# A change to a kernel

A Trainium2 kernel in Tile. Each change is traced through the code before it is run; then its result is given, and at the end why.

## The inputs

From the reference program:

~~~python
D_MODEL = 1024
BATCH = 1
SEQ = 2048
DEPTH = 2
N_MIXERS = 2
EPS = 1e-6
SSM_EXPAND = 2
SSM_D_INNER = SSM_EXPAND * D_MODEL
SSM_HEAD_DIM = 64
SSM_HEADS = SSM_D_INNER // SSM_HEAD_DIM
SSM_GROUPS = 8
SSM_HEADS_PER_GROUP = SSM_HEADS // SSM_GROUPS
SSM_STATE = 128
SSM_CONV = 4
SSM_CHUNK = 128
SSM_BC_DIM = SSM_GROUPS * SSM_STATE
SSM_CONV_DIM = SSM_D_INNER + 2 * SSM_BC_DIM
SSM_IN_DIM = SSM_D_INNER + SSM_CONV_DIM + SSM_HEADS
ATT_HEAD_DIM = 64
ATT_Q_HEADS = D_MODEL // ATT_HEAD_DIM
ATT_KV_HEADS = 4
ATT_GQA = ATT_Q_HEADS // ATT_KV_HEADS
ATT_WIDTH = ATT_Q_HEADS * ATT_HEAD_DIM
ATT_KV_WIDTH = ATT_KV_HEADS * ATT_HEAD_DIM
ATT_IN_DIM = 2 * ATT_WIDTH + 2 * ATT_KV_WIDTH
WINDOW = 128
ATT_BLOCK = 128
ROPE_THETA = 500000.0
ROPE_DIM = ATT_HEAD_DIM // 4
N_SSM_LAYERS = (DEPTH + 1) // 2
N_ATT_LAYERS = DEPTH // 2
kernel_name = "hybrid_ssd_swa_sink_trunk"
_drawn_inputs = setup_inputs
def setup_inputs(seed: int = 0) -> dict:
    key = jax.random.key(seed)
    ks = jax.random.split(key, 16)
    f32 = jnp.float32
    nS, nA = N_SSM_LAYERS, N_ATT_LAYERS
    x = jax.random.normal(ks[0], (BATCH, SEQ, D_MODEL), f32)
    positions = jnp.broadcast_to(jnp.arange(SEQ, dtype=jnp.int32), (BATCH, SEQ))
    pre_norm = 1.0 + 0.1 * jax.random.normal(ks[1], (DEPTH, D_MODEL), f32)
    post_norm = 1.0 + 0.1 * jax.random.normal(ks[2], (DEPTH, D_MODEL), f32)
    ssm_w_in = jax.random.normal(ks[3], (nS, D_MODEL, SSM_IN_DIM), f32) * D_MODEL ** -0.5
    ssm_conv_w = jax.random.normal(ks[4], (nS, SSM_CONV, SSM_CONV_DIM), f32) * SSM_CONV ** -0.5
    ssm_conv_b = 0.02 * jax.random.normal(ks[5], (nS, SSM_CONV_DIM), f32)
    dt0 = jnp.exp(jax.random.uniform(ks[6], (nS, SSM_HEADS), f32)
                  * (np.log(0.1) - np.log(0.001)) + np.log(0.001)).astype(f32)
    ssm_dt_bias = dt0 + jnp.log(-jnp.expm1(-dt0))
    ssm_a_log = jnp.log(jax.random.uniform(ks[7], (nS, SSM_HEADS), f32, 1.0, 16.0))
    ssm_d = 1.0 + 0.1 * jax.random.normal(ks[8], (nS, SSM_HEADS), f32)
    ssm_gate_norm = 1.0 + 0.1 * jax.random.normal(ks[9], (nS, SSM_D_INNER), f32)
    ssm_w_out = jax.random.normal(ks[10], (nS, SSM_D_INNER, D_MODEL), f32) * SSM_D_INNER ** -0.5
    att_w_in = jax.random.normal(ks[11], (nA, D_MODEL, ATT_IN_DIM), f32) * D_MODEL ** -0.5
    att_sinks = 0.5 * jax.random.normal(ks[12], (nA, ATT_Q_HEADS), f32)
    att_w_out = jax.random.normal(ks[13], (nA, ATT_WIDTH, D_MODEL), f32) * ATT_WIDTH ** -0.5
    return {"x": x, "positions": positions, "pre_norm": pre_norm, "post_norm": post_norm,
            "ssm_w_in": ssm_w_in, "ssm_conv_w": ssm_conv_w, "ssm_conv_b": ssm_conv_b,
            "ssm_dt_bias": ssm_dt_bias, "ssm_a_log": ssm_a_log, "ssm_d": ssm_d,
            "ssm_gate_norm": ssm_gate_norm, "ssm_w_out": ssm_w_out,
            "att_w_in": att_w_in, "att_sinks": att_sinks, "att_w_out": att_w_out}
def setup_inputs(seed=0):
    import zlib
    import numpy as np
    out = dict(_drawn_inputs(seed))
    spreads = {}
    factors = {'att_sinks': 8.0}
    for name, (base, spread) in spreads.items():
        noise = np.random.default_rng([zlib.crc32(name.encode()), seed]).standard_normal(out[name].shape)
        drawn = base * np.exp(spread * noise) if base else spread * noise
        out[name] = __import__('jax').numpy.asarray(drawn.astype(out[name].dtype))
    for name, factor in factors.items():
        out[name] = (out[name] * factor).astype(out[name].dtype)
    return out
~~~

## The kernel

This version passes the check below. Parts that the changes do not touch are left out, as marked.

~~~python
import math
from contextlib import ExitStack
import numpy as np
import concourse.bass as bass
import concourse.tile as tile
from concourse import mybir
from concourse._compat import with_exitstack
from concourse.masks import make_identity
F32 = mybir.dt.float32
F32R = mybir.dt.float32r
I32 = mybir.dt.int32
U32 = mybir.dt.uint32
AF = mybir.ActivationFunctionType
ALU = mybir.AluOpType
AX = mybir.AxisListType
PSUM = bass.MemoryType.PSUM
DRAM = bass.MemoryType.DRAM
P = 128
T = 2048
D = 1024
KD = D // P
DI = 2048
NG = 8
NH = 32
BLK = 512
EPS = 1e-6
XOFF = DI
BOFF = 2 * DI
COFF = 2 * DI + 1024
DTOFF = 2 * DI + 2048
QW = 1024
KVW = 256
AIN = 2560
def drain(g):
    for _ in g:
        pass
def interleave(main, cost, side, n_side):
    done, at = 0, 0.0
    for w in main:
        at += w
        want = min(n_side, int(at * n_side / cost))
        while done < want:
            next(side, None)
            done += 1
    drain(side)
class Trunk:
    def __init__(self, tc, io, out):
        self.tc = tc
        self.nc = tc.nc
        self.io = io
        self.out = out
    def consts(self, pool):
        nc = self.nc
        self.ident = pool.tile([P, P], F32, name="ident")
        make_identity(nc, self.ident)
        self.identr = pool.tile([P, P], F32R, name="identr")
        nc.vector.tensor_copy(self.identr, self.ident)
        self.ones = pool.tile([P, P], F32, name="ones")
        nc.gpsimd.memset(self.ones, 1.0)
        self.triu = pool.tile([P, P], F32, name="triu")
        nc.gpsimd.affine_select(self.triu, self.ones, pattern=[[1, P]], compare_op=ALU.is_ge,
                                fill=0.0, base=0, channel_multiplier=-1)
        self.mhalf = pool.tile([P, 1], F32, name="mhalf")
        nc.vector.memset(self.mhalf, -0.5)
    def rsqrt(self, out, ss, scale, eps, eng_scale=None):
        nc = self.nc
        nc.vector.tensor_scalar(out, ss, scale, eps, ALU.mult, ALU.add)
        nc.gpsimd.tensor_tensor(out, out, self.mhalf, ALU.pow)
    def mm3(self, ps, sh, sl, mh, ml, first, last):
        nc = self.nc
        nc.tensor.matmul(ps, sh, mh, start=first, stop=False)
        nc.tensor.matmul(ps, sh, ml, start=False, stop=False)
        nc.tensor.matmul(ps, sl, mh, start=False, stop=last)
    def prep(self, src, b, wn, hs, rss=None):
        nc = self.nc
        hi = self.big.tile([P, KD, BLK], F32R, tag="big", name="hi")
        lo = self.big.tile([P, KD, BLK], F32R, tag="big", name="lo")
        hs.append((hi, lo))
        n = BLK // P
        xts, rs = [], []
        def load(i):
            if i < n:
                xt = self.px.tile([P, D], F32, tag="px", name="xt")
                nc.sync.dma_start(xt, src[b * BLK + i * P:b * BLK + (i + 1) * P, :])
                xts.append(xt)
        def stats(i):
            if i >= n:
                return
            if rss is not None:
                rs.append(rss[:, 4 * b + i:4 * b + i + 1])
                return
            ss = self.sm.tile([P, 1], F32, tag="pss", name="ss", bufs=4)
            nc.scalar.activation(self.junk, xts[i], AF.Square, accum_out=ss)
            rs.append(self.sm.tile([P, 1], F32, tag="prs", name="rs", bufs=4))
            self.rsqrt(rs[i], ss, 1.0 / D, EPS)
        load(0)
        wn = wn() if callable(wn) else wn
        load(1)
        load(2)
        yield 0.0
        stats(0)
        for i in range(n):
            load(i + 3)
            stats(i + 1)
            xt = xts[i]
            nc.vector.scalar_tensor_tensor(xt, xt, rs[i], wn, ALU.mult, ALU.mult)
            for h in range(2):
                pool = self.pp if h else self.tp
                pt = pool.tile([P, 4, P], F32, tag="pj" if h else "tr", name="pt")
                for k in range(4):
                    nc.tensor.transpose(pt[:, k, :], xt[:, (4 * h + k) * P:(4 * h + k + 1) * P], self.ident)
                hv = hi[:, 4 * h:4 * h + 4, i * P:(i + 1) * P]
                lv = lo[:, 4 * h:4 * h + 4, i * P:(i + 1) * P]
                nc.scalar.activation(hv, pt, AF.Copy)
                nc.vector.tensor_tensor(lv, pt, hv.bitcast(F32), ALU.subtract)
            yield 0.0
    def split_w(self, src, cols):
        nc = self.nc
        kt = src.shape[0] // P
        raw = self.wp.tile([P, kt, cols], F32, tag="wr", name="wraw")
        nc.sync.dma_start(raw, src.rearrange("(k p) c -> p k c", p=P))
        hi = self.wp.tile([P, kt, cols], F32R, tag="wh", name="whi")
        nc.scalar.activation(hi, raw, AF.Copy)
        lo = self.wp.tile([P, kt, cols], F32R, tag="wl", name="wlo")
        nc.gpsimd.tensor_tensor(lo, raw, hi.bitcast(F32), ALU.subtract)
        return hi, lo
    def rope_tables(self, wp):
        nc = self.nc
        NT = T // P
        pi = wp.tile([NT, P], I32, name="posi")
        nc.sync.dma_start(pi, self.io["positions"][0].rearrange("(i p) -> i p", p=P))
        pf = wp.tile([NT, P], F32, name="posf")
        nc.vector.tensor_copy(pf, pi)
        pt = self.tp.tile([P, NT], F32, tag="tr", name="pt")
        nc.tensor.transpose(pt, pf, self.ident[0:NT, 0:NT])
        ang = wp.tile([P, NT, 8], F32, name="ang")
# ... lines 137 to 139 left out
        n = wp.tile([P, NT, 8], F32, name="rn")
# ... lines 141 to 143 left out
        nh = wp.tile([P, NT, 8], F32, name="rnh")
# ... lines 145 to 167 left out
    def out_load(self, ws, pool, tag, w_out, k0, nk, scale):
        nc = self.nc
        raws = []
        def load(j):
            if j < nk:
                raws.append(self.px.tile([P, D], F32, tag="px", name="oraw"))
                nc.sync.dma_start(raws[j], w_out[(k0 + j) * P:(k0 + j + 1) * P, :])
# ... lines 175 to 177 left out
        for j in range(nk):
            load(j + 2)
            if j % 4 == 0:
                hi = pool.tile([P, 4, D], F32R, tag=tag, name="oh")
                lo = pool.tile([P, 4, D], F32R, tag=tag, name="ol")
# ... lines 183 to 188 left out
    def out_piece(self, st, ws, src, i, k0, nk, kt, gated):
        nc = self.nc
        ts = slice(i * P, (i + 1) * P)
        yr = self.wp.tile([P, nk, P], F32, tag="wr", name="yr")
        nc.sync.dma_start(yr, src[k0 * P:(k0 + nk) * P, ts].rearrange("(k p) t -> p k t", p=P))
        yh = self.wp.tile([P, nk, P], F32R, tag="wh", name="yh")
        nc.scalar.activation(yh, yr, AF.Copy)
        yl = self.wp.tile([P, nk, P], F32R, tag="wl", name="yl")
        nc.gpsimd.tensor_tensor(yl, yr, yh.bitcast(F32), ALU.subtract)
        if gated:
            nc.scalar.activation(yr, yr, AF.Square, scale=0.5)
            red = self.sm.tile([P, P], F32, tag="red", name="red", bufs=3)
# ... lines 201 to 205 left out
        if k0 == 0:
            st["u"] = [self.pp.tile([P, 512], F32, tag="pj", name="u") for _ in range(2)]
# ... lines 208 to 215 left out
    def out_finish(self, st, i, xin, xout, pw, gated, rs=None):
        nc = self.nc
        ts = slice(i * P, (i + 1) * P)
        def small(name):
            return self.sm.tile([P, 1], F32, tag=name, name=name, bufs=2)
        xt = self.px.tile([P, D], F32, tag="px", name="xt")
        nc.sync.dma_start(xt, xin[ts, :])
        s2 = self.sm.tile([P, 2], F32, tag="s2", name="s2", bufs=2)
# ... lines 224 to 228 left out
        if gated:
            sy = self.tp.tile([P, 1], F32, tag="tr", name="sy")
# ... lines 231 to 239 left out
        v = self.px.tile([P, D], F32, tag="px", name="v")
# ... lines 241 to 249 left out
    def att(self, ctx, x1, oT, wn, rs1, hs0, wout, sts):
        nc, io = self.nc, self.io
        w_in = io["att_w_in"][0]
        KO, VO, GO = QW, QW + KVW, QW + 2 * KVW
        if True:
# ... lines 255 to 258 left out
            nsink = cp.tile([P, 16], F32, name="nsink")
            nc.sync.dma_start(nsink, io["att_sinks"][0].partition_broadcast(P))
            nc.vector.tensor_scalar(nsink, nsink, -1.0, None, ALU.mult)
            tril = cp.tile([P, P], F32, name="tril")
            nc.gpsimd.affine_select(tril, self.ones, pattern=[[-1, P]], compare_op=ALU.is_ge,
                                    fill=0.0, base=0, channel_multiplier=1)
            mprev = cp.tile([P, P], F32, name="mprev")
            nc.vector.tensor_tensor(mprev, self.ones, self.triu, ALU.subtract)
            tmask = tril.bitcast(U32).unsqueeze(1).to_broadcast([P, 2, P])
            ksave = [cp.tile([P, 2, P], F32R, name=f"ksave{n}") for n in range(4)]
            vsave = [cp.tile([P, 64], F32, name=f"vsave{n}") for n in range(4)]
            NS = 64
            S = [dict() for _ in range(NS)]
            gates = {}
            hss = {}
            def load_qkv(kv):
                ws = []
                for k in range(KD):
                    raw = wp.tile([P, 384], F32, tag="qr", name="qr", bufs=4)
# ... lines 278 to 281 left out
                    hi = wp.tile([P, 384], F32R, tag="qh", name="qh", bufs=10)
                    nc.scalar.activation(hi, raw, AF.Copy)
                    lo = wp.tile([P, 384], F32R, tag="ql", name="ql", bufs=10)
# ... lines 285 to 287 left out
            def gate_mm(kv, s, hs, wg):
                zz = ap.tile([P, 2, BLK], F32, tag="zz", name="zz")
                gates[kv, s] = zz
                hi, lo = hs[s]
                for c in range(2):
                    wh, wl = wg[c]
                    ps = self.pp.tile([P, BLK], F32, tag="pj", name="ps")
                    for k in range(KD):
                        self.mm3(ps, wh[:, k, :], wl[:, k, :], hi[:, k, :], lo[:, k, :], k == 0, k == KD - 1)
                        yield 0.65
                    nc.scalar.activation(zz[:, c, :], ps, AF.Tanh, scale=0.5)
                    nc.vector.scalar_tensor_tensor(zz[:, c, :], zz[:, c, :], 1.0, ps, ALU.add, ALU.mult)
            def proj(n, ws, hs):
# ... lines 301 to 303 left out
                ps = self.pp.tile([P, 6, 64], F32, tag="pj", name="ps")
# ... lines 305 to 310 left out
                qf = ap.tile([P, 5, 64], F32, tag="qf", name="qf")
                nc.scalar.activation(qf[:, :, 16:64], ps[:, 0:5, 16:64], AF.Copy)
                vt = vsave[kv] if (hf == 0 and i == 7) else ap.tile([P, 64], F32, tag="vt", name="vt", bufs=6)
                nc.vector.tensor_copy(vt, ps[:, 5, :])
                ti = 8 * hf + i
                m1 = ap.tile([P, 5, 16], F32, tag="m1", name="m1")
                m2 = ap.tile([P, 5, 16], F32, tag="m2", name="m2")
                def bc(t, a, b):
                    return t[:, ti, a:b].unsqueeze(1).to_broadcast([P, 5, b - a])
                nc.vector.tensor_tensor(m1, ps[:, 0:5, 0:16], bc(self.cs2, 0, 16), ALU.mult)
                nc.vector.tensor_tensor(m2[:, :, 0:8], ps[:, 0:5, 8:16], bc(self.sn2, 0, 8), ALU.mult)
                nc.vector.tensor_tensor(m2[:, :, 8:16], ps[:, 0:5, 0:8], bc(self.sn2, 8, 16), ALU.mult)
                nc.vector.tensor_tensor(qf[:, :, 0:16], m1, m2, ALU.add)
                qs = ap.tile([P, 4, 2, 64], F32R, tag="qs", name="qs")
                nc.scalar.activation(qs[:, :, 0, :], qf[:, 0:4, :], AF.Copy)
                nc.gpsimd.tensor_tensor(qs[:, :, 1, :], qf[:, 0:4, :], qs[:, :, 0, :].bitcast(F32), ALU.subtract)
                ks = ap.tile([P, 2, 2, 64], F32R, tag="ks", name="ks")
# ... lines 328 to 331 left out
            def stage_a(n):
                hf, kv, i = n // 32, n // 8 % 4, n % 8
                qs, ks = S[n]["qs"], S[n]["ks"]
                tq = self.tp.tile([P, 4, P], F32, tag="tr", name="tq")
                for r in range(4):
                    nc.tensor.transpose(tq[:, r, :].bitcast(F32R), qs[:, r].rearrange("p a b -> p (a b)"), self.identr)
                qT = ap.tile([P, 4, P], F32R, tag="qT", name="qT")
                nc.scalar.activation(qT, tq, AF.Copy)
                tk = self.pp.tile([P, 2, P], F32, tag="pj", name="tk")
                for v in range(2):
                    nc.tensor.transpose(tk[:, v, :].bitcast(F32R), ks[:, v].rearrange("p a b -> p (a b)"), self.identr)
                if i == 0:
                    kk = ap.tile([P, 2, 2 * P], F32R, tag="kk", name="kk", bufs=3)
# ... lines 345 to 349 left out
                if i < 7:
                    k2 = ap.tile([P, 2, 2 * P], F32R, tag="kk", name="kk", bufs=3)
# ... lines 352 to 356 left out
            def stage_b(n):
                hf, kv, i = n // 32, n // 8 % 4, n % 8
                first = hf == 0 and i == 0
                qT, kk = S[n]["qT"], S[n]["kk"]
                s = ap.tile([P, 4, P], F32, tag="s", name="s")
                a = P if first else 0
                if first:
                    nc.vector.memset(s, -1e30)
                for r2 in range(2):
                    sc = cpp.tile([P, 2, 2 * P], F32, tag="sc", name="sc", bufs=2)
                    for e in range(2):
                        for v in range(2):
                            nc.tensor.matmul(sc[:, e, a:], qT[:, 2 * r2 + e, :], kk[:, v, a:],
                                             start=v == 0, stop=v == 1)
                    sv = s[:, 2 * r2:2 * r2 + 2, :]
                    if not first:
                        nc.scalar.activation(sv, sc[:, :, 0:P], AF.Copy)
                    nc.vector.copy_predicated(sv, tmask, sc[:, :, P:2 * P])
                mx = ap.tile([P, 4], F32, tag="mx", name="mx")
                nc.vector.reduce_max(mx, s, axis=AX.X)
                nm = ap.tile([P, 4], F32, tag="nm", name="nm")
                ns = nsink[:, 4 * kv:4 * kv + 4]
                nc.vector.scalar_tensor_tensor(nm, mx, -0.125, ns, ALU.mult, ALU.min)
                es = ap.tile([P, 4], F32, tag="es", name="es")
                nc.vector.tensor_tensor(es, nm, ns, ALU.subtract)
                nc.scalar.activation(es, es, AF.Exp)
                ds = ap.tile([P, 4], F32, tag="ds", name="ds")
# ... lines 384 to 390 left out
            def stage_c(n):
                hf, kv, i = n // 32, n // 8 % 4, n % 8
                p = S[n]["p"]
                tt = self.tp.tile([P, 4, P], F32, tag="tr", name="tt")
                for r in range(4):
                    nc.tensor.transpose(tt[:, r, :], p[:, r, :], self.ident)
                pc = ap.tile([P, 4, P], F32, tag="pc", name="pc")
                nc.vector.tensor_tensor(pc, tt, self.triu.unsqueeze(1).to_broadcast([P, 4, P]), ALU.mult)
                pp = None
                if not (hf == 0 and i == 0):
                    pp = ap.tile([P, 4, P], F32, tag="pp", name="pp")
                    nc.vector.tensor_tensor(pp, tt, mprev.unsqueeze(1).to_broadcast([P, 4, P]), ALU.mult)
                S[n].update(pc=pc, pp=pp)
            def stage_d(n):
                hf, kv, i = n // 32, n // 8 % 4, n % 8
                pc, pp, vt = S[n]["pc"], S[n]["pp"], S[n]["vt"]
                ot = cpp.tile([P, 2, P], F32, tag="o", name="ot")
                vp = None
                if pp is not None:
                    vp = S[n - 1]["vt"] if i else vsave[kv]
                pv = pc.rearrange("p (a e) i -> p e a i", e=2)
                for e in range(2):
                    nc.tensor.matmul(ot[64 * e:64 * e + 64], vt, pv[:, e], start=True, stop=pp is None)
                if pp is not None:
                    pv = pp.rearrange("p (a e) i -> p e a i", e=2)
                    for e in range(2):
                        nc.tensor.matmul(ot[64 * e:64 * e + 64], vp, pv[:, e], start=False, stop=True)
                if i % 2 == 0:
                    og = ap.tile([P, 2, 2 * P], F32, tag="og", name="og")
                    S[n]["og"] = og
                else:
                    og = S[n - 1]["og"]
                zz = gates[kv, i // 4]
                nc.vector.tensor_tensor(og[:, :, (i % 2) * P:(i % 2) * P + P], ot,
                                        zz[:, :, (i % 4) * P:(i % 4) * P + P], ALU.mult)
                if i % 2 == 1:
                    t0 = (8 * hf + i - 1) * P
                    nc.sync.dma_start(
                        oT[256 * kv:256 * kv + 256, t0:t0 + 2 * P].rearrange("(a p) t -> p a t", p=P), og)
            def lagged(f, n):
                if 0 <= n < NS:
                    f(n)
            gate = iter(())
            head = iter(())
            hs = hs0
            for n in range(NS + 3):
                pr = iter(())
                if n < NS:
                    hf, kv, i = n // 32, n // 8 % 4, n % 8
                    if n == 28:
                        hs2 = []
                        pre = self.prep(x1, 2, wn, hs2, rs1)
                        next(pre)
                    if 28 <= n < 32:
                        next(pre)
                    if n == 32:
                        drain(pre)
                        hs = hs2
                    if n % 32 == 0:
                        pre = self.prep(x1, 2 * hf + 1, wn, hs, rs1)
                        next(pre)
                    if i == 0:
                        wg = [self.split_w(w_in[:, GO + 256 * kv + P * c:GO + 256 * kv + P * c + P], P)
                              for c in range(2)]
                        ws = load_qkv(kv)
                    if i % 4 == 0:
                        drain(gate)
                        gate = gate_mm(kv, i // 4, hs, wg)
                        if n % 32 == 0:
                            drain(gate)
                    if n % 32 < 4:
                        next(pre)
                    pr = proj(n, ws, hs)
                if n == NS - 4:
                    drain(self.out_load(wout, self.big, "big", io["att_w_out"][0], 0, 4, lambda k: 0.5))
                if n == NS:
                    drain(self.out_load(wout, self.big, "big", io["att_w_out"][0], 4, 4, lambda k: 0.5))
                    def heads():
                        for j in range(2):
                            yield from self.out_piece(sts[j], wout, oT, j, 0, 4, KD, False)
                    head = heads()
                def part(last=False):
                    next(pr, None)
                    next(gate, None)
                    next(head, None)
                    if n % 4 != 3:
                        next(gate, None) if not last else None
                    if last:
                        drain(pr)
                part()
                lagged(stage_c, n - 3)
# ... lines 482 to 487 left out
                if n % 4 == 2:
                    drain(gate)
            drain(head)
    def ssm_consts(self, pool):
        nc, io = self.nc, self.io
        def bcast(ap, n, name):
            t = pool.tile([P, n], F32, name=name)
            nc.sync.dma_start(t, ap.partition_broadcast(P))
            return t
        self.abc = bcast(io["ssm_a_log"][0], NH, "abc")
        nc.scalar.activation(self.abc, self.abc, AF.Exp)
        nc.vector.tensor_scalar(self.abc, self.abc, -1.0, None, ALU.mult)
        self.dtb = bcast(io["ssm_dt_bias"][0], NH, "dtb")
        d = bcast(io["ssm_d"][0], NH, "dall")
        self.dch = pool.tile([P, NH // 2], F32, name="dch")
        d2 = d.rearrange("p (t two) -> p t two", two=2)
        nc.vector.tensor_copy(self.dch[0:64], d2[0:64, :, 0])
        nc.vector.tensor_copy(self.dch[64:P], d2[64:P, :, 1])
        self.cw = pool.tile([P, 4, 32], F32, name="cw")
        self.cb = pool.tile([P, 32], F32, name="cb")
        rows = self.px.tile([P, 8, P], F32, tag="px", name="rows")
        rw, rb, rg = rows[:, 0, :], rows[0:32, 1, :], rows[0:16, 2, :]
        nc.sync.dma_start(rw, io["ssm_conv_w"][0].rearrange("k (t p) -> (k t) p", p=P))
        nc.sync.dma_start(rb, io["ssm_conv_b"][0].rearrange("(t p) -> t p", p=P))
        pt = self.tp.tile([P, P], F32, tag="tr", name="pt")
        nc.tensor.transpose(pt, rw, self.ident)
        nc.vector.tensor_scalar(self.cw.rearrange("p k t -> p (k t)"), pt, 0.5, None, ALU.mult)
        pt = self.tp.tile([P, 32], F32, tag="tr", name="pt")
        nc.tensor.transpose(pt, rb, self.ident[0:32, 0:32])
        nc.vector.tensor_scalar(self.cb, pt, 0.5, None, ALU.mult)
        nc.sync.dma_start(rg, io["ssm_gate_norm"][0].rearrange("(t p) -> t p", p=P))
        pt = self.tp.tile([P, 16], F32, tag="tr", name="pt")
        nc.tensor.transpose(pt, rg, self.ident[0:16, 0:16])
        nc.vector.tensor_scalar(self.gn, pt, 0.5, None, ALU.mult)
        self.halo = pool.tile([P, 32, 3], F32, name="halo")
        self.hsave = [pool.tile([P, 256], F32, name=f"hsave{g}") for g in range(NG)]
    def dt_proj(self, pool, hs, tabs, atd):
        nc, io = self.nc, self.io
        raw = self.wp.tile([P, KD, NH], F32, tag="wr", name="dtraw")
        nc.sync.dma_start(raw, io["ssm_w_in"][0][:, DTOFF:DTOFF + NH].rearrange("(k p) c -> p k c", p=P))
        ws = self.wp.tile([P, KD, 2, NH], F32R, tag="wh", name="dtw")
        nc.scalar.activation(ws[:, :, 0, :], raw, AF.Copy)
        nc.gpsimd.tensor_tensor(ws[:, :, 1, :], raw, ws[:, :, 0, :].bitcast(F32), ALU.subtract)
        tps = self.tp.tile([P, 8, 2, NH], F32, tag="tr", name="tps")
        for s in range(2):
            ps = self.pp.tile([2 * NH, BLK], F32, tag="pj", name="ps")
            for k in range(KD):
                for m, h in enumerate(hs[s]):
                    nc.tensor.matmul(ps, ws[:, k, :, :].rearrange("p a h -> p (a h)"), h[:, k, :],
                                     start=k == 0 and m == 0, stop=k == KD - 1 and m == 1)
            cm = self.px.tile([P, D], F32, tag="px", name="cm")[0:2 * NH, 0:BLK]
            nc.vector.tensor_copy(cm, ps)
            for c in range(4):
                nc.tensor.transpose(tps[:, 4 * s + c, :, :].rearrange("p a h -> p (a h)"),
                                    cm[:, c * P:(c + 1) * P], self.ident[0:2 * NH, 0:2 * NH])
        tmp = self.px.tile([P, 4, 256], F32, tag="px", name="tmp")
        v = tmp[:, 0, :].rearrange("p (c h) -> p c h", h=NH)
# ... lines 545 to 551 left out
        nc.vector.tensor_scalar(s, u, 2.0, None, ALU.add)
        yield
        nc.vector.reciprocal(s, s)
        yield
        nc.vector.tensor_tensor(s, s, u, ALU.mult)
        q = tmp[:, 3, :]
# ... lines 558 to 561 left out
        for c in cs[1:]:
            yield
            nc.vector.scalar_tensor_tensor(r, r, c, q, ALU.add, ALU.mult)
        nc.vector.scalar_tensor_tensor(r, r, 2.0, s, ALU.add, ALU.mult)
        yield "tables"
        dt = pool.tile([P, 8, NH], F32, tag="dt", name="dt", bufs=1)
        dtf = dt.rearrange("p c h -> p (c h)")
# ... lines 569 to 571 left out
        acp = self.pp.tile([P, 256], F32, tag="pj", name="acp")
        nc.tensor.matmul(acp, self.triu, vf, start=True, stop=True)
        acs = pool.tile([P, 8, NH], F32, tag="acs", name="acs", bufs=1)
        acsf = acs.rearrange("p c h -> p (c h)")
        nc.vector.tensor_copy(acsf, acp)
        tot = self.pp.tile([P, 256], F32, tag="pj", name="tot")
        nc.tensor.matmul(tot, self.ones, vf, start=True, stop=True)
        cd = pool.tile([P, 8, NH], F32, tag="cd", name="cd", bufs=1)
        nc.scalar.activation(cd.rearrange("p c h -> p (c h)"), tot, AF.Exp)
        w2 = pool.tile([P, 8, NH], F32, tag="w2", name="w2", bufs=1)
# ... lines 582 to 586 left out
        a4 = self.px.tile([P, 4, 64], F32, tag="px", name="a4")
        nc.vector.tensor_copy(a4, acs.rearrange("p c (g r) -> p r (c g)", r=4))
        tps = self.pp.tile([64, 4, P], F32, tag="pj", name="tps")
        for r in range(4):
            nc.tensor.transpose(tps[:, r, :], a4[:, r, :], self.ident)
        at = self.px.tile([P, D], F32, tag="px", name="at")[0:64, 0:512]
        nc.vector.tensor_copy(at, tps.rearrange("p r l -> p (r l)"))
        nc.sync.dma_start(atd, at)
        tabs.update(dt=dt, acs=acs, cd=cd, w2=w2, atd=atd)
    def ssm_proj(self, ap, hs, hf, g, res, preps, dtg, tail, start):
        nc = self.nc
        w_in = self.io["ssm_w_in"][0]
        plan = {"B": (BOFF + g * P, 16 + g), "C": (COFF + g * P, 24 + g),
                "x0": (XOFF + 2 * g * P, 2 * g), "x1": (XOFF + (2 * g + 1) * P, 2 * g + 1),
                "z0": (2 * g * P, None), "z1": ((2 * g + 1) * P, None)}
        order = [(n, s) for n in plan for s in range(2)]
        if preps:
            yield from preps[0]
            order[0:4] = [("B", 0), ("C", 0), ("B", 1), ("C", 1)]
        if tail:
            order[8:12] = [("z0", 0), ("z1", 0), ("z0", 1), ("z1", 1)]
        ws = {}
        dt_done = False
        for at, (name, s) in enumerate(order):
            if preps and 0 < at < 2:
                for _ in range(2):
                    yield next(preps[1])
            if preps and at == 2:
                yield from preps[1]
            col, ct = plan[name]
            if s == 0:
                ws[name] = self.split_w(w_in[:, col:col + P], P)
            wh, wl = ws[name]
            if at == 0 and preps:
                next(preps[1])
            hi, lo = hs[s]
            ps = self.pp.tile([P, BLK], F32, tag="pj", name="ps")
            for k in range(KD):
                self.mm3(ps, wh[:, k, :], wl[:, k, :], hi[:, k, :], lo[:, k, :], k == 0, k == KD - 1)
                if k % 2 == 1:
                    yield 1.3
                    if tail and at > 9:
                        next(tail, None)
                    if dtg and at > 4 and not dt_done:
                        dt_done = next(dtg, None) == "tables"
            if start and at == 0:
                start()
            if ct is None:
                zz = ap.tile([P, BLK], F32, tag=name, name="zz", bufs=3)
                nc.scalar.activation(zz, ps, AF.Tanh, scale=0.5)
                nc.vector.scalar_tensor_tensor(zz, zz, 1.0, ps, ALU.add, ALU.mult)
                res[name, s] = zz
                continue
            raw = ap.tile([P, 3 + BLK], F32, tag="raw", name="raw", bufs=2)
            if hf == 0 and s == 0:
                nc.vector.memset(raw[:, 0:3], 0.0)
            else:
                nc.vector.tensor_copy(raw[:, 0:3], self.halo[:, ct, :])
            nc.scalar.activation(raw[:, 3:3 + BLK], ps, AF.Copy)
            if not (hf == 1 and s == 1):
                nc.vector.tensor_copy(self.halo[:, ct, :], raw[:, BLK:BLK + 3])
            acc = ap.tile([P, BLK], F32, tag="cacc", name="acc", bufs=2)
            nc.scalar.activation(acc, ps, AF.Identity, bias=self.cb[:, ct:ct + 1],
                                 scale=self.cw[:, 3, ct:ct + 1])
            for j in range(3):
                nc.vector.scalar_tensor_tensor(acc, raw[:, j:j + BLK], self.cw[:, j, ct:ct + 1],
                                               acc, ALU.mult, ALU.add)
            sx = ap.tile([P, BLK], F32, tag=name, name="sx", bufs=4 if name in ("B", "C") else 3)
# ... lines 655 to 657 left out
    def ssm_scan(self, sp, yp, tabs, hf, g, res, yT):
        nc = self.nc
        dt, acs, cd, w2, atd = (tabs[k] for k in ("dt", "acs", "cd", "w2", "atd"))
        hprev = self.hsave[g] if hf else None
        ysb = None
        abs_ = []
        def load(c):
            ab = sp.tile([P, 4, P], F32, tag="ab", name="ab")
            j = c * 8 + g
            nc.sync.dma_start(ab.rearrange("p r l -> p (r l)"), atd[j].partition_broadcast(P))
            abs_.append(ab)
        def stage1(c):
            ab = abs_[c]
# ... lines 671 to 673 left out
            pt = (yp.tile([P, 4, P], F32, tag="y", name="pt", bufs=2) if c % 2
                  else self.tp.tile([P, 4, P], F32, tag="tr", name="pt"))
            nc.tensor.transpose(pt[:, 0, :], x0[:, sl], self.ident)
            nc.tensor.transpose(pt[:, 1, :], x1[:, sl], self.ident)
            nc.tensor.transpose(pt[:, 2, :], Bt[:, sl], self.ident)
            nc.tensor.matmul(pt[:, 3, :], Bt[:, sl], Ct[:, sl], start=True, stop=True)
            xv = pt[:, 0:2, :].rearrange("p a (h d) -> p (a h) d", d=64)
            xd = sp.tile([P, 4, 64], F32, tag="xd", name="xd")
            hb = dt[:, c, 4 * g:4 * g + 4].unsqueeze(2).to_broadcast([P, 4, 64])
            nc.vector.tensor_tensor(xd, xv, hb, ALU.mult)
            xw = sp.tile([P, 4, 64], F32, tag="xw", name="xw", bufs=1)
# ... lines 685 to 687 left out
            xh = sp.tile([P, 256], F32R, tag="xh", name="xh")
            nc.scalar.activation(xh, xf, AF.Copy)
            xl = sp.tile([P, 256], F32R, tag="xl", name="xl")
            nc.gpsimd.tensor_tensor(xl, xf, xh.bitcast(F32), ALU.subtract)
            bh = sp.tile([P, P], F32R, tag="bh", name="bh")
            nc.scalar.activation(bh, pt[:, 2, :], AF.Copy)
            bl = sp.tile([P, P], F32R, tag="bl", name="bl")
            nc.vector.tensor_tensor(bl, pt[:, 2, :], bh.bitcast(F32), ALU.subtract)
            cbm = sp.tile([P, P], F32, tag="cbm", name="cbm")
            nc.vector.tensor_tensor(cbm, pt[:, 3, :], self.triu, ALU.mult)
            dec = sp.tile([P, 4, P], F32, tag="dec", name="dec")
            for r in range(4):
                nc.scalar.activation(dec[:, r, :], ab[:, r, :], AF.Relu, scale=-1.0,
                                     bias=acs[:, c, 4 * g + r:4 * g + r + 1])
            ce = None
            if not (hf == 0 and c == 0):
                ce = ab
                nc.scalar.activation(ce, ab, AF.Exp)
                nc.gpsimd.tensor_tensor(ce, ce, Ct[:, sl].unsqueeze(1).to_broadcast([P, 4, P]), ALU.mult)
            nc.scalar.activation(dec, dec, AF.Exp, scale=-1.0)
            nc.vector.tensor_tensor(dec, dec, cbm.unsqueeze(1).to_broadcast([P, 4, P]), ALU.mult)
            return xd, (bh, bl, xh, xl), dec, ce
        def stage2(c, st, hprev, ysb):
            s, o = divmod(c, 4)
            sl = slice(o * P, (o + 1) * P)
            xd, bx, dec, ce = st
            sps = yp.tile([P, 256], F32, tag="st", name="sps")
            self.mm3(sps, *bx, True, True)
            hn = self.hsave[g] if (hf == 0 and c == 7) else sp.tile([P, 256], F32, tag="hst", name="hn")
            if hprev is None:
                nc.vector.tensor_copy(hn, sps)
            elif not (hf == 1 and c == 7):
                hb = cd[:, c, 4 * g:4 * g + 4].unsqueeze(2).to_broadcast([P, 4, 64])
                hd = sp.tile([P, 4, 64], F32, tag="hd", name="hd", bufs=1)
                nc.gpsimd.tensor_tensor(hd, hprev.rearrange("p (h d) -> p h d", d=64), hb, ALU.mult)
                nc.vector.tensor_tensor(hn, hd.rearrange("p h d -> p (h d)"), sps, ALU.add)
            yt = yp.tile([P, 2, P], F32, tag="y", name="yt", bufs=2)
            for pr in range(2):
                for e in range(2):
                    r = 2 * pr + e
                    nc.tensor.matmul(yt[64 * e:64 * e + 64, pr, :], xd[:, r, :], dec[:, r, :],
                                     start=True, stop=ce is None)
                if ce is not None:
                    for e in range(2):
                        r = 2 * pr + e
                        nc.tensor.matmul(yt[64 * e:64 * e + 64, pr, :], hprev[:, 64 * r:64 * r + 64], ce[:, r, :],
                                         start=False, stop=True)
            for pr in range(2):
# ... lines 736 to 739 left out
                nc.gpsimd.tensor_tensor(yv, yv, res[f"z{pr}", s][:, sl], ALU.mult)
            return hn
        load(0)
        load(1)
        st = stage1(0)
        yield
        for c in range(8):
            s, o = divmod(c, 4)
            if o % 2 == 0:
                ysb = sp.tile([P, 2, 2 * P], F32, tag="ysb", name="ysb")
            nxt = stage1(c + 1) if c < 7 else None
            yield
            hprev = stage2(c, st, hprev, ysb)
            if c < 6:
                load(c + 2)
            st = nxt
            if o % 2 == 1:
                t0 = (8 * hf + c - 1) * P
                nc.sync.dma_start(
                    yT[2 * g * P:(2 * g + 2) * P, t0:t0 + 2 * P].rearrange("(a p) t -> p a t", p=P), ysb)
            yield
    def pool(self, ctx, name, bufs=1, **kw):
        return ctx.enter_context(self.tc.tile_pool(name=name, bufs=bufs, reuse_waits="tile", **kw))
    def bcast(self, pool, ap, **kw):
        t = pool.tile([P, D], F32, name="bc", **kw)
        self.nc.sync.dma_start(t, ap.partition_broadcast(P))
        return t
    def run(self, ctx):
        tc, nc, io = self.tc, self.nc, self.io
        dp = ctx.enter_context(tc.tile_pool(name="scratch", bufs=1, space=DRAM))
        yT = dp.tile([DI, T], F32, name="yT")
        x1 = dp.tile([T, D], F32, name="x1")
        atds = [dp.tile([64, 512], F32, name=f"atd{hf}") for hf in range(2)]
        oT = dp.tile([D, T], F32, name="oT")
        x = io["x"][0]
        cp = self.pool(ctx, "consts")
        self.big = self.pool(ctx, "big", 4)
        self.px = self.pool(ctx, "px", 5)
        self.wp = self.pool(ctx, "wp", 2)
        self.sm = self.pool(ctx, "sm", 2)
        self.pp = self.pool(ctx, "pp", 4, space=PSUM)
        self.tp = self.pool(ctx, "tp", 1, space=PSUM)
        self.consts(cp)
        self.junk = cp.tile([P, D], mybir.dt.bfloat16, name="junk")
        self.gn = cp.tile([P, 16], F32, name="gn")
        self.cs2 = cp.tile([P, T // P, 16], F32, name="cs2")
        self.sn2 = cp.tile([P, T // P, 16], F32, name="sn2")
        with ExitStack() as actx:
            ac = self.pool(actx, "a_c")
            ap = self.pool(actx, "a_a", 2)
            sp = self.pool(actx, "a_s", 2)
            yp = self.pool(actx, "a_p", 1, space=PSUM)
            side = iter(())
            def wn():
                return self.bcast(cp, io["pre_norm"][0], tag="wn")
            w_out = io["ssm_w_out"][0]
            sts = [dict() for _ in range(T // P)]
            ws, hnext = [], []
            pieces = [self.out_piece(sts[i], ws, yT, i, 0, 8, 16, True) for i in range(2)]
            def scale(k):
                return self.gn[:, k:k + 1]
            load = self.out_load(ws, self.big, "big", w_out, 0, 8, scale)
            def first(scan):
                next(load)
                next(pieces[0])
                yield
                for _ in range(4):
                    next(scan)
                    yield
                    next(load)
                    yield
                for _ in range(3):
                    next(scan)
                    yield
            for hf in range(2):
                tabs = {}
                hs, hnext = hnext, []
                for g in range(NG):
                    res = {}
                    preps, dtg, tail = None, None, None
                    if g == 0:
                        preps = [self.prep(x, s, wn, hs) if hf == 0 and s == 0 else iter(()) if s == 0
                                 else self.prep(x, 2 * hf + s, wn, hs) for s in range(2)]
                        dtg = self.dt_proj(ac, hs, tabs, atds[hf])
                    if hf == 0 and g == 0:
                        drain(preps[0])
                    start = (lambda: self.ssm_consts(ac)) if hf == 0 and g == 0 else None
                    scan = self.ssm_scan(sp, yp, tabs, hf, g, res, yT)
                    if g == NG - 1:
                        tail = self.prep(x, 2, wn, hnext) if hf == 0 else first(scan)
                    cost = 56 if g == 0 else 52 if hf and g == NG - 1 else 58
                    interleave(self.ssm_proj(ap, hs, hf, g, res, preps, dtg, tail, start), cost, side, 17)
                    if dtg:
                        drain(dtg)
                    if tail:
                        drain(tail)
                    side = scan
            tails = [self.out_piece(sts[i], ws, yT, i, 8, 8, 16, True) for i in range(2)]
            def head():
                next(pieces[1])
                for w in pieces[0]:
                    next(load, None)
                    yield w
                next(tails[0])
                yield from pieces[1]
            interleave(head(), 15, side, 10)
        wn = self.bcast(cp, io["pre_norm"][1], tag="wn")
        rs1 = cp.tile([P, T // P], F32, name="rs1")
        hs = []
        with ExitStack() as bctx:
            bp = self.pool(bctx, "b_w", 4)
            bc = self.pool(bctx, "b_c")
            load = self.out_load(ws, bp, "bw", w_out, 8, 8, scale)
            drain(load)
            pw = self.bcast(bc, io["post_norm"][0])
            for i in range(T // P):
                if i > 1:
                    drain(self.out_piece(sts[i], ws, yT, i, 0, 8, 16, True))
                tail = tails[i] if i < 2 else self.out_piece(sts[i], ws, yT, i, 8, 8, 16, True)
                if i == T // P - 1:
                    interleave(tail, 10, self.prep(x1, 0, wn, hs, rs1), 5)
                else:
                    drain(tail)
                self.out_finish(sts[i], i, x, x1, pw, True, rs1[:, i:i + 1])
                if i == 2:
                    self.rope_tables(bc)
        ws, sts = [], [dict() for _ in range(T // P)]
        with ExitStack() as cctx:
            self.att(cctx, x1, oT, wn, rs1, hs, ws, sts)
        with ExitStack() as dctx:
            dc = self.pool(dctx, "d_c")
            pw = self.bcast(dc, io["post_norm"][1])
            for i in range(T // P):
                for k0 in (0, 4):
                    if i < 2 and k0 == 0:
                        continue
                    drain(self.out_piece(sts[i], ws, oT, i, k0, 4, KD, False))
                self.out_finish(sts[i], i, x1, self.out, pw, False)
def trunk(tc, io, out):
    t = Trunk(tc, io, out)
    with ExitStack() as ctx:
        t.run(ctx)
_INS = ["x", "positions", "pre_norm", "post_norm", "ssm_w_in", "ssm_conv_w", "ssm_conv_b", "ssm_dt_bias",
        "ssm_a_log", "ssm_d", "ssm_gate_norm", "ssm_w_out", "att_w_in", "att_sinks", "att_w_out"]
def kernel(**inputs):
    import concourse.bacc as bacc
    from concourse.bass_utils import run_bass_kernel_spmd
    nc = bacc.Bacc("TRN2", target_bir_lowering=False, num_devices=1)
    arrays, io = {}, {}
    for name in _INS:
        a = np.ascontiguousarray(inputs[name])
        arrays[f"in_{name}"] = a
        io[name] = nc.dram_tensor(f"in_{name}", a.shape, mybir.dt.from_np(a.dtype), kind="ExternalInput").ap()
    out = nc.dram_tensor("out_x", (1, T, D), F32, kind="ExternalOutput").ap()
    with tile.TileContext(nc) as tc:
        trunk(tc, io, out[0])
    r = run_bass_kernel_spmd(nc, [arrays], core_ids=[0])
    return r.results[0]["out_x"]
~~~

## The check

Each version is built for the chip and then run in the instruction-level simulator with its race detector on. The run must end, and the outputs must be finite and agree with the reference within bounds. A version can fail by a data race, a semaphore race, a deadlock, NaN or inf, wrong values, a read of memory that it has not written, or a refusal by the build. The simulator fills memory that was never written with NaN and refuses most reads of bytes that still belong to an earlier tile. Tile gives a tile its slot at its first write; tiles of one tag take their slots in the order in which the code first writes them, while other ready work may be reordered; a deadlock over slots is found when the kernel is built.

## Change 1, to the kernel above

~~~diff
--- before.py
+++ after.py
@@ -505,20 +505,17 @@
         nc.vector.tensor_copy(self.dch[64:P], d2[64:P, :, 1])
         self.cw = pool.tile([P, 4, 32], F32, name="cw")
         self.cb = pool.tile([P, 32], F32, name="cb")
-        rows = self.px.tile([P, 8, P], F32, tag="px", name="rows")
-        rw, rb, rg = rows[:, 0, :], rows[0:32, 1, :], rows[0:16, 2, :]
-        nc.sync.dma_start(rw, io["ssm_conv_w"][0].rearrange("k (t p) -> (k t) p", p=P))
-        nc.sync.dma_start(rb, io["ssm_conv_b"][0].rearrange("(t p) -> t p", p=P))
+        rows = pool.tile([P, 2, P], F32, name="rows")
+        nc.sync.dma_start(rows[:, 0, :], io["ssm_conv_w"][0].rearrange("k (t p) -> (k t) p", p=P))
+        nc.sync.dma_start(rows[0:32, 1, :], io["ssm_conv_b"][0].rearrange("(t p) -> t p", p=P))
+        nc.sync.dma_start(rows[32:48, 1, :], io["ssm_gate_norm"][0].rearrange("(t p) -> t p", p=P))
         pt = self.tp.tile([P, P], F32, tag="tr", name="pt")
-        nc.tensor.transpose(pt, rw, self.ident)
+        nc.tensor.transpose(pt, rows[:, 0, :], self.ident)
         nc.vector.tensor_scalar(self.cw.rearrange("p k t -> p (k t)"), pt, 0.5, None, ALU.mult)
-        pt = self.tp.tile([P, 32], F32, tag="tr", name="pt")
-        nc.tensor.transpose(pt, rb, self.ident[0:32, 0:32])
-        nc.vector.tensor_scalar(self.cb, pt, 0.5, None, ALU.mult)
-        nc.sync.dma_start(rg, io["ssm_gate_norm"][0].rearrange("(t p) -> t p", p=P))
-        pt = self.tp.tile([P, 16], F32, tag="tr", name="pt")
-        nc.tensor.transpose(pt, rg, self.ident[0:16, 0:16])
-        nc.vector.tensor_scalar(self.gn, pt, 0.5, None, ALU.mult)
+        pt = self.tp.tile([P, 48], F32, tag="tr", name="pt")
+        nc.tensor.transpose(pt, rows[0:48, 1, :], self.ident[0:48, 0:48])
+        nc.vector.tensor_scalar(self.cb, pt[:, 0:32], 0.5, None, ALU.mult)
+        nc.vector.tensor_scalar(self.gn, pt[:, 32:48], 0.5, None, ALU.mult)
         self.halo = pool.tile([P, 32, 3], F32, name="halo")
         self.hsave = [pool.tile([P, 256], F32, name=f"hsave{g}") for g in range(NG)]
     def dt_proj(self, pool, hs, tabs, atd):
@@ -600,12 +597,36 @@
                 "x0": (XOFF + 2 * g * P, 2 * g), "x1": (XOFF + (2 * g + 1) * P, 2 * g + 1),
                 "z0": (2 * g * P, None), "z1": ((2 * g + 1) * P, None)}
         order = [(n, s) for n in plan for s in range(2)]
+        ws, pss = {}, {}
+        def weights(name):
+            col = plan[name][0]
+            ws[name] = self.split_w(w_in[:, col:col + P], P)
+        def products(name, s, t0=0, t1=BLK):
+            if name not in ws:
+                weights(name)
+            wh, wl = ws[name]
+            hi, lo = hs[s]
+            if (name, s) not in pss:
+                pss[name, s] = self.pp.tile([P, BLK], F32, tag="pj", name="ps")
+            for k in range(KD):
+                self.mm3(pss[name, s][:, t0:t1], wh[:, k, :], wl[:, k, :], hi[:, k, t0:t1], lo[:, k, t0:t1],
+                         k == 0, k == KD - 1)
+                if k % 2 == 1:
+                    yield 1.3
+        if start:
+            next(preps[0])
+            weights("B")
+            next(preps[0])
+            next(preps[0])
+            yield from products("B", 0, 0, BLK // 2)
+            next(preps[0])
+            weights("C")
+            yield from products("C", 0, 0, BLK // 2)
         if preps:
             yield from preps[0]
             order[0:4] = [("B", 0), ("C", 0), ("B", 1), ("C", 1)]
         if tail:
             order[8:12] = [("z0", 0), ("z1", 0), ("z0", 1), ("z1", 1)]
-        ws = {}
         dt_done = False
         for at, (name, s) in enumerate(order):
             if preps and 0 < at < 2:
@@ -613,22 +634,18 @@
                     yield next(preps[1])
             if preps and at == 2:
                 yield from preps[1]
-            col, ct = plan[name]
-            if s == 0:
-                ws[name] = self.split_w(w_in[:, col:col + P], P)
-            wh, wl = ws[name]
+            ct = plan[name][1]
             if at == 0 and preps:
+                if not start:
+                    weights(name)
                 next(preps[1])
-            hi, lo = hs[s]
-            ps = self.pp.tile([P, BLK], F32, tag="pj", name="ps")
-            for k in range(KD):
-                self.mm3(ps, wh[:, k, :], wl[:, k, :], hi[:, k, :], lo[:, k, :], k == 0, k == KD - 1)
-                if k % 2 == 1:
-                    yield 1.3
-                    if tail and at > 9:
-                        next(tail, None)
-                    if dtg and at > 4 and not dt_done:
-                        dt_done = next(dtg, None) == "tables"
+            for w in products(name, s, BLK // 2 if start and at < 2 else 0):
+                yield w
+                if tail and at > 9:
+                    next(tail, None)
+                if dtg and at > 4 and not dt_done:
+                    dt_done = next(dtg, None) == "tables"
+            ps = pss[name, s]
             if start and at == 0:
                 start()
             if ct is None:
@@ -790,8 +807,11 @@
             sp = self.pool(actx, "a_s", 2)
             yp = self.pool(actx, "a_p", 1, space=PSUM)
             side = iter(())
+            wns = []
             def wn():
-                return self.bcast(cp, io["pre_norm"][0], tag="wn")
+                if not wns:
+                    wns.append(self.bcast(cp, io["pre_norm"][0], tag="wn"))
+                return wns[0]
             w_out = io["ssm_w_out"][0]
             sts = [dict() for _ in range(T // P)]
             ws, hnext = [], []
@@ -821,8 +841,6 @@
                         preps = [self.prep(x, s, wn, hs) if hf == 0 and s == 0 else iter(()) if s == 0
                                  else self.prep(x, 2 * hf + s, wn, hs) for s in range(2)]
                         dtg = self.dt_proj(ac, hs, tabs, atds[hf])
-                    if hf == 0 and g == 0:
-                        drain(preps[0])
                     start = (lambda: self.ssm_consts(ac)) if hf == 0 and g == 0 else None
                     scan = self.ssm_scan(sp, yp, tabs, hf, g, res, yT)
                     if g == NG - 1:
~~~

### Trace

1. The diff, hunk by hunk.
 - `ssm_consts`: `rows` moves from `self.px` (tag "px") to `pool` (a_c, bufs 1) as [P, 2, P]. The gate norm lands in `rows[32:48, 1, :]`. One transpose of 48 rows replaces two, and `cb` and `gn` read columns 0:32 and 32:48 of one "tr" bank.
 - `ssm_proj`: new `weights` and `products`, dicts `ws` and `pss`. A `start` prologue steps `preps[0]` and runs B and C over columns 0:256 of their "pj" banks.
 - Main loop: it uses `products`, from column 256 where `start and at < 2`, and takes `ps` from `pss`.
 - `run`: `wn()` caches one tile in `wns`, and the early `drain(preps[0])` is gone.

2. Packed constants. Are the bytes read by the new transpose all written? `rows[0:32, 1, :]` gets `ssm_conv_b` (4096 = 32 x 128), and `rows[32:48, 1, :]` gets `ssm_gate_norm` (2048 = 16 x 128). The transpose reads `rows[0:48, 1, :]` only, so partitions 48 to 127 of slice 1 stay unread. The output is [128, 48] fp32, 192 bytes in one bank. Its input, identity and output start at partition 0, and `ident[0:48, 0:48]` is an identity. `pt[:, 0:32]` fits `cb` [P, 32], and `pt[:, 32:48]` fits `gn` [P, 16]. VectorE may read PSUM, and each instruction has one PSUM input. The values equal the old ones.

3. Slots around the constants. "tr" has one slot: the first `pt` is read by the `cw` line before the second is first written, so the slot comes free. "px" loses one user, which only loosens it.

4. Space grows by 1024 bytes in a_c, and the a_ phase is full enough to add up. Bytes per partition:
 - consts: four [P, P] 2048, mhalf 32, junk 2048, gn 64, cs2 and sn2 2048, wn 4096, rs1 64; 10400.
 - big: 4 x 16384 = 65536. px: 5 x 4096 = 20480. wp: 3 tags x 2 x 4096 = 24576.
 - sm, printed tags: pss 128, prs 128, red 1536, s2 64; 1856.
 - a_c: abc, dtb, dall 384, dch 64, cw 512, cb 128, halo 384, hsave 8192, dt/acs/cd/w2 4096, rows 1024; 14784.
 - a_a: z0, z1 12288; raw 2 x 2080 = 4160; cacc 4096; B, C 16384; x0, x1 12288; 49216.
 - a_s: ab 4096, xd 2048, xw 1024, xh 2048, xl 2048, bh, bl, cbm 3072, dec 4096, hst 2048, hd 1024, ysb 4096; 25600.
 The sum is 212448. The Trainium skill's SBUF page gives about 208 KiB usable, so a few hundred bytes remain. The `small(name)` tiles of `out_finish` cost 64 bytes per name, and their lines are left out. Only a few names fit. The printed lines fit, with a thin margin that stays the largest uncertainty.

5. Yield count of `preps[0]`. `prep` yields once after its loads, then once per i = 0..3, five in all. The prologue's first `next` does loads and `wn`, and appends `(hi, lo)` to `hs`. The next two do i = 0 and i = 1, which fill token columns 0:128 and 128:256 of all eight k (h = 0 and 1). `products("B", 0, 0, 256)` reads `hi[:, k, 0:256]` and `lo[:, k, 0:256]`, exactly those. The fourth `next` does i = 2, then C reads 0:256. `yield from preps[0]` does i = 3 and ends. B and C from 256 to 512 follow, with i = 2 and 3 written. No column is read before its write, and `hs[0]` exists before `products` takes it.

6. Accumulation in halves of a bank. Does the second half's `start=True` harm the first? B columns 0:256 run k = 0..7, start only at k = 0 and stop at k = 7. The later group clears the bits of the whole bank, yet the Trainium skill's PSUM page says only bits are cleared and data remains. The first group is already finished and never adds again. All reads of `ps` (the evacuating `activation` calls) come after the second group. C sits in another bank, since two live tiles do not share one. The two halves cover 0:512, so no column is unwritten.

7. "pj" slots, four. First writes in order: prep pt i=0, i=1, B, pt i=2, C, pt i=3, then `preps[1]` pt i=0 and i=1 at `at == 1`. Does any need wait on something traced after it? Even in strict rotation pt of `preps[1]` i=0 (seventh) takes B's slot, and B's readers are traced at `at == 0`. The ninth, at `at == 2`, takes C's slot, whose readers are traced at `at == 1`. Before that only B and C are held, leaving two slots for transposes. B's evacuation needs `cb` and `cw` from `start()`, which uses "tr" only. No cycle appears.

8. SBUF slots. "big" has four: hi and lo of both preps, as before. "px": `preps[0]` writes four, then `preps[1]` loads three at `at == 0`; the last two of them wait for tiles whose readers were all traced. "wr", "wh", "wl" have two each: B and C are live, and x0 comes at `at == 4` after B1 and C1 have been traced. `dt_proj` takes "wr" and "wh" when `at > 4`, as before. "raw" and "cacc" are unchanged.

9. The main loop with `start` None. At hf = 1, g = 0, `preps[0]` is `iter(())`; at `at == 0`, `weights("B")` precedes `next(preps[1])`, the old order. `products` finds B in `ws`. For g = 1..7, weights load on the first call with s = 0, and s = 1 finds the name. In the tail order, ("z0", 0), ("z1", 0) precede their s = 1 parts. `tail` and `dtg` are stepped after each 1.3 yield, also after the last one, as the old k loop did. A new `ws` and `pss` per call keep stale groups out.

10. `interleave` at hf = 0, g = 0 sees extra 1.3 yields, but `side` is `iter(())`, so pacing changes nothing. The other groups yield the same totals.

11. Cached `wn`. Tag "wn" has one slot in `cp`. Previously each call brought the same data again; now a single tile serves four preps. The later `wn = self.bcast(..., pre_norm[1])` is traced after all of them, so its write waits for their reads. Rebinding the local name does not touch `wns`, and `prep` tests `callable(wn)` on the function passed in.

12. Weighing. No fault is found for data, PSUM bits, slots or order. The riskiest new access is the half-bank group of B and C; `k == 0, k == KD - 1` closes each group before the other half starts. The remaining doubt is the thin SBUF margin against unseen small tiles, which would be a build refusal. The forecast is a pass.

Verdict before the run: it passes the check (chance of passing: 80 in 100).

### Result

The version passed the check.

## Why change 1 passed

A near version read memory that it had not written, or went out of bounds:

~~~text
RuntimeError: Attempt to read data for sbuf tensor hi_112 (id: 15) accessed memory that's partially uninitialized
~~~

From that version to this one:

~~~diff
--- before.py
+++ after.py
@@ -618,4 +618,5 @@
             weights("B")
             next(preps[0])
+            next(preps[0])
             yield from products("B", 0, 0, BLK // 2)
             next(preps[0])
~~~

The place most easily broken is the prologue that starts B before its block is fully prepared. `prep` yields once after its loads, then once per `i`, and trip `i` writes `hi[:, 4 * h:4 * h + 4, i * P:(i + 1) * P]` and the same part of `lo`. `products("B", 0, 0, BLK // 2)` reads columns 0:256, so trips 0 and 1 must be traced first. That takes three `next(preps[0])`: loads, columns 0:128, columns 128:256.

The near version has two. Only 0:128 of the block is written when the first `mm3` reads `hi[:, k, t0:t1]` up to 256. The message, `sbuf tensor hi_112` "partially uninitialized", fits that: half of the range is written, half is not. It names no instruction, so the pairing with the B product is likely, but no other line differs. The added `next(preps[0])` supplies the missing columns. C follows trip 2, and `yield from preps[0]` writes 384:512 before the second halves.

The deciding rule comes from the code and the message: Tile orders a read behind writes already traced and cannot supply one traced later.

Splitting each bank is sound too. Each first half ends at `k == KD - 1`, and by the skill's PSUM page the later start clears bits, not data.

On a chip. No chip run of this version is shown, and a pass in the simulator leaves that open.

The trace in hindsight. Step 5 decided it: it counted five yields and matched trips 0 and 1 to columns 0:256, the exact count the near version gets wrong. Step 6 closed the PSUM risk. Recounted, the SBUF sum of step 4 is 212448 bytes, a few hundred below the limit of about 208 KiB; it rests on the printed tiles, since `out_finish` and other lines are left out, and the build's acceptance settles that doubt. The slot order of step 7 also recounts: in strict rotation the seventh "pj" write would take B's slot and the ninth C's, with readers traced at `at == 0` and `at == 1`. The pass agrees with it.

To carry over. When a consumer is moved ahead of a generator's end, count the `next` calls, including the initial yield that writes nothing, and compare the columns written so far with the slice the consumer reads.
